# A change to a kernel

A Trainium2 kernel in Tile. Each change is traced through the code before it is run; then its result is given, and at the end why.

## The inputs

From the reference program:

~~~python
D_MODEL = 1024
BATCH = 1
SEQ = 256
DEPTH = 1
PLE_DIM = 256
DIFF_HEADS = 4
DIFF_HEAD_DIM = 64
DIFF_WIDTH = DIFF_HEADS * 2 * DIFF_HEAD_DIM
MOBA_HEADS = 8
MOBA_HEAD_DIM = 64
MOBA_WIDTH = MOBA_HEADS * MOBA_HEAD_DIM
MOBA_BLOCK = 256
MOBA_TOPK = 3
ROT_DIM = 16
ROPE_THETA = 500000.0
Q_CHUNK = 128
N_BRANCHES = 2
IN_COLS = 4 * DIFF_WIDTH + 4 * MOBA_WIDTH + N_BRANCHES * D_MODEL
EPS = 1e-6
SUBLN_EPS = 1e-5
D_MIX = D_MODEL
HEAD_DIM = 64
NSA_HEADS = 8
NSA_KV_HEADS = 2
NSA_WIDTH = NSA_HEADS * HEAD_DIM
KV_W = NSA_KV_HEADS * HEAD_DIM
CONV_GROUPS = 8
CONV_WIDTH = D_MIX - NSA_WIDTH
CONV_K = 3
CMP_BLK = 32
CMP_STRIDE = 16
SEL_BLK = 64
SEL_TOPN = 8
WINDOW = 512
Q_BLK = 64
FORCE_SCORE = 1e4
REL_BUCKETS = 32
REL_MAX_DIST = 128
PEER_HEADS = 8
PEER_NKEYS = 128
PEER_EXPERTS = PEER_NKEYS * PEER_NKEYS
PEER_QDIM = 128
PEER_TOPK = 16
PEER_CHUNK = 128
IN_COLS_2 = sum(IN_SIZES)
SPLIT_POINTS = tuple(int(v) for v in np.cumsum(IN_SIZES)[:-1])
def setup_inputs(seed=0):
    out = dict(first_inputs(seed))
    for name, value in second_inputs(seed + 1).items():
        if name != "x":
            out[name + "_2"] = value
    return out
def setup_inputs(seed=0):
    import zlib
    import numpy as np
    out = dict(_drawn_inputs(seed))
    spreads = {}
    factors = {'norm_g': 4.678,
     'lambda_k1': 6.171,
     'lambda_q2': 6.301,
     'lambda_k2': 2.765,
     'subln_g': 8.0,
     'ln_ffn_g_2': 4.019,
     'cmp_pe_k_2': 8.0,
     'cmp_pe_v_2': 3.416,
     'norm_attn_g_2': 4.507,
     'norm_conv_g_2': 4.831}
    for name, (base, spread) in spreads.items():
        noise = np.random.default_rng([zlib.crc32(name.encode()), seed]).standard_normal(out[name].shape)
        drawn = base * np.exp(spread * noise) if base else spread * noise
        out[name] = __import__('jax').numpy.asarray(drawn.astype(out[name].dtype))
    for name, factor in factors.items():
        out[name] = (out[name] * factor).astype(out[name].dtype)
    return out
~~~

## The kernel

This version passes the check below. Parts that the changes do not touch are left out, as marked.

~~~python
import math
from contextlib import ExitStack
import numpy as np
import concourse.bass as bass
import concourse.tile as tile
from concourse import mybir
from concourse._compat import with_exitstack
F32 = mybir.dt.float32
F32R = mybir.dt.float32r
U32 = mybir.dt.uint32
AF = mybir.ActivationFunctionType
OP = mybir.AluOpType
AX = mybir.AxisListType
PSUM = bass.MemoryType.PSUM
DRAM = bass.MemoryType.DRAM
P = 128
S = 256
D = 1024
NT = 2
KD = 8
BIG = 1e30
LAM0 = 0.8 - 0.6 * math.exp(-0.3 * 0)
C_ID = 0
C_MASK = C_ID + 128
C_COS = C_MASK + 256
C_SIN = C_COS + 32
C_IOTA = C_SIN + 32
C_I16 = C_IOTA + 128
C_TOK = C_I16 + 16
C_BLK = C_TOK + 1
C_ROW = C_BLK + 8
C_END = C_ROW + 1
def _bucket(dist):
    n = np.maximum(dist, 0)
    r = np.log(np.maximum(n, 1).astype(np.float32) / np.float32(16)) / np.float32(math.log(8.0))
    large = 16 + (r * np.float32(16)).astype(np.int32)
    return np.where(n < 16, n, np.minimum(large, 31))
# ... lines 38 to 63 left out
G_NORM, G_MIX, G_FFN = 0, 8, 16
G_NA, G_NC = 24, 28
G_CONV = 32
G_BM = 44
G_SUB = G_BM + 48
G_PE = G_SUB + 1
G_END = G_PE + 32
R_FG, R_LNF, R_C, R_LAM = 0, 1024, 2048, 3072
R_END = 3072 + 256
SLOT = [0, 4, 1, 5, 2, 6, 3, 7]
def _chunk(w):
    k = w.shape[0] // P
    return w.reshape(k, P, w.shape[1]).transpose(1, 0, 2)
def _prep(a):
# ... lines 78 to 126 left out
    o["keys"] = kb.reshape(P, 8, 2 * P)
    o["u"] = a["peer_u_2"][0].reshape(P, P, KD, P).transpose(1, 3, 2, 0)
    o["v"] = a["peer_v_2"][0].reshape(P, P, D).transpose(1, 0, 2)
    o["cst"], o["oh"] = _consts()
    return {k: np.ascontiguousarray(v, np.float32) for k, v in o.items()}
class Even:
    def __init__(self, pool):
        self.pool = pool
    def tile(self, shape, dtype, **kw):
        n = int(np.prod(shape[1:]))
        if n % 16 == 0:
            return self.pool.tile(shape, dtype, **kw)
        t = self.pool.tile([shape[0], -(-n // 16) * 16], dtype, **kw)[:, :n]
        if len(shape) == 2:
            return t
        names = "abc"[:len(shape) - 1]
        return t.rearrange(f"p ({' '.join(names)}) -> p {' '.join(names)}", **dict(zip(names, shape[1:])))
@with_exitstack
def tile_block(ctx, tc, d, out, NK=40, CONV="0.2 0.2 1.1 1.1 1.2", K1=4, M0=7, MR=65, ML=8, MQ=40, WB=3, NTAIL=3, WARM=7):
    nc = tc.nc
    V, A, G, T = nc.vector, nc.scalar, nc.gpsimd, nc.tensor
    uid = [0]
    def nm(s):
        uid[0] += 1
        return f"{s}_{uid[0]}"
    const = Even(ctx.enter_context(tc.tile_pool(name="const", bufs=1)))
    wp = Even(ctx.enter_context(tc.tile_pool(name="wp", bufs=3)))
    dram = ctx.enter_context(tc.tile_pool(name="dram", bufs=1, space=DRAM))
    psum = ctx.enter_context(tc.tile_pool(name="psum", bufs=1, space=PSUM))
    def gp():
        return psum.tile([P, 512], F32, name=nm("pg"), tag="pg", bufs=3)
    def sp():
        return psum.tile([P, 512], F32, name=nm("sc"), tag="sc", bufs=3)
    po_n = [0]
    def op_():
        po_n[0] += 1
        return psum.tile([P, 512], F32, name=nm("po"), tag=f"po{po_n[0] % 2}", bufs=1)
    def oa_():
        return psum.tile([P, 512], F32, name=nm("po"), tag="po0", bufs=1)
    ga_n = [0]
    def ga_():
        ga_n[0] += 1
        if ga_n[0] % 4 == 0:
            return psum.tile([P, 512], F32, name=nm("pg"), tag="po1", bufs=1)
        return gp()
    outer = ExitStack()
    xp = Even(outer.enter_context(tc.tile_pool(name="xp", bufs=1)))
    small = outer.enter_context(tc.tile_pool(name="small", bufs=3))
    x = xp.tile([P, NT, D], F32, name="x")
    cst = const.tile([P, C_END], F32, name="cst")
    cols = const.tile([P, G_END], F32, name="cols")
# ... lines 178 to 180 left out
    nc.scalar.dma_start(cols, d["cols"])
    ident = cst[:, C_ID:C_ID + P]
    maskD = cst[:, C_MASK:C_MASK + 2 * P]
    ones = const.tile([P, 1], F32, name="ones")
    V.memset(ones, 1.0)
    edge = ctx.enter_context(tc.tile_pool(name="edge", bufs=1, side="right"))
    mhalf = edge.tile([P, 24], F32, name="mhalf")
    V.memset(mhalf, -0.5)
    modc = const.tile([P, 48], F32, name="modc")
    hThi = const.tile([P, KD, S], F32R, name="hThi")
    hTlo = const.tile([P, KD, S], F32R, name="hTlo")
    gt_d = dram.tile([2, D], F32, name="gt_d")
    g1_d = dram.tile([P, P, P], F32, name="g1_d")
    g_flat = g1_d.rearrange("i j (t o) -> (i j t) o", o=1)
    cB = xp.tile([P, D], F32, name="cB")
    gt1B = xp.tile([P, D], F32, name="gt1B")
    bias = xp.tile([P, 8, S], F32, name="bias")
    r1 = xp.tile([P, 32], F32, name="r1")
    z_ = bias[:, 0, :]
    V.memset(z_, 0.0)
    for _ in range(WARM):
        T.matmul(op_()[:, 0:S], z_[:, 0:P], z_, start=True, stop=True)
    def keep_warm(n, bank):
        t = bank()
        for _ in range(n):
            tc.keep_in_program_order(T.matmul(t[:, 0:S], ident, maskD, start=True, stop=True))
    def rsq(out_ap, ss, n, eps, pool=None):
        w = ss.shape[-1]
        t = (pool or small).tile([P, 8], F32, name=nm("rv"), tag="rv")
        G.tensor_scalar(t[:, :w], ss, 1.0 / n, eps, op0=OP.mult, op1=OP.add)
        G.tensor_tensor(out_ap, t[:, :w], mhalf[:, :w], op=OP.pow)
    def split(src, hi, lo, lo_eng=None):
        A.activation(hi, src, AF.Copy)
        (lo_eng or V).tensor_tensor(lo, src, hi.bitcast(F32), op=OP.subtract)
    mod_rate = [M0, 0, MR]
    wt_n, mod_pool, mod_left = [0], [], [ML]
    def wtile(src, n=1024, lo_eng=None, parts=1):
        f = wp.tile([P, 1024], F32, name=nm("wf"), tag="wf", bufs=4)
        nc.sync.dma_start(f[:, :n], src)
        h = wp.tile([P, 1024], F32R, name=nm("wh"), tag="wh", bufs=3)
        l = wp.tile([P, 1024], F32R, name=nm("wl"), tag="wl", bufs=3)
        for i in range(parts):
            c_ = slice(i * n // parts, (i + 1) * n // parts)
            split(f[:, c_], h[:, c_], l[:, c_], lo_eng)
        wt_n[0] += 1
        if mod_pool and len(mod_order) > mod_left[0] and (wt_n[0] - mod_rate[0]) * mod_rate[2] >= 100 * (49 - mod_rate[1] - len(mod_order)):
            mod_step(mod_pool[0])
        return h, l
    def mm3(dst, lh, ll, k, tt, h, l, first, last):
        t = slice(tt * P, tt * P + P)
        c = 0
        for p in dst if isinstance(dst, list) else [dst]:
            w = h.shape[-1] // len(dst) if isinstance(dst, list) else h.shape[-1]
            p, hh, l_ = p[:, :w], h[:, c:c + w], l[:, c:c + w]
            T.matmul(p, lh[:, k, t], hh, start=first, stop=False)
            T.matmul(p, lh[:, k, t], l_, start=False, stop=False)
            T.matmul(p, ll[:, k, t], hh, start=False, stop=last)
            c += w
    def gemm_nat(pst, src, lh, ll, nk=KD, n=512, last=True, w0=None):
        for kp in range(nk // 2):
            h, l = w0 if w0 and kp == 0 else wtile(src[:, 2 * kp:2 * kp + 2, :].rearrange("p a b -> p (a b)"), 2 * n)
            for kk in range(2):
                k = 2 * kp + kk
                o = slice(n * kk, n * kk + n)
                for tt in range(NT):
                    mm3(pst[tt], lh, ll, k, tt, h[:, o], l[:, o], k == 0, last and k == nk - 1)
    def pieces(n, g):
        for tt in range(NT):
            ps = g[tt] if isinstance(g[tt], list) else [g[tt]]
            w = 512 // len(ps)
            for i, p in enumerate(ps):
                c = 512 * n + w * i
                yield tt, n + i, n == 1 and i == len(ps) - 1, p[:, :w], slice(c, c + w)
    def gemm_tail(pst, src, lh, ll, k0, nk, first, last):
        ws = [wtile(src[:, 2 * kp:2 * kp + 2, :].rearrange("p a b -> p (a b)")) for kp in range(2)]
        for tt in range(NT):
            for i, p in enumerate(pst[tt] if isinstance(pst[tt], list) else [pst[tt]]):
                w = 512 // (len(pst[tt]) if isinstance(pst[tt], list) else 1)
                for kk in range(4):
                    h, l = ws[kk // 2]
                    o = slice(512 * (kk % 2) + w * i, 512 * (kk % 2) + w * i + w)
                    mm3(p, lh, ll, k0 + kk, tt, h[:, o], l[:, o], first and kk == 0, last and kk == 3)
    def gemm_T(pst, src, lo_eng=None, parts=1):
        for kp in range(KD // 2):
            h, l = wtile(src[:, 2 * kp:2 * kp + 2, :].rearrange("p a b -> p (a b)"), lo_eng=lo_eng, parts=parts)
            for kk in range(2):
                k = 2 * kp + kk
                for b in range(4):
                    o = slice(512 * kk + 128 * b, 512 * kk + 128 * b + 128)
                    dst = pst[b // 2][:, (b % 2) * S:(b % 2) * S + S]
                    T.matmul(dst, h[:, o], hThi[:, k, :], start=(k == 0 and b % 2 == 0), stop=False,
                             skip_group_check=True)
                    T.matmul(dst, h[:, o], hTlo[:, k, :], start=False, stop=False, skip_group_check=True)
                    T.matmul(dst, l[:, o], hThi[:, k, :], start=False, stop=(k == KD - 1 and b % 2 == 1),
                             skip_group_check=True)
    def transpose_rows(tp, src, nk, emit, step=3, between=None):
        for g0 in range(0, nk // 2, step):
            ks = range(g0, min(g0 + step, nk // 2))
            ts = {k2: tp() for k2 in ks}
            for tt in range(NT):
                for k2 in ks:
                    for kk in range(2):
                        k = 2 * k2 + kk
                        T.transpose(ts[k2][:, kk * S + tt * P:kk * S + tt * P + P], src(tt)[:, k * P:k * P + P], ident)
                if between and g0 == 0:
                    between(tt)
            for k2 in ks:
                for kk in range(2):
                    emit(2 * k2 + kk, ts[k2][:, kk * S:kk * S + S])
    def emit_scaled(hi, lo, sc_of):
        def f(k, p):
            s = sc_of(k)
            A.activation(hi[:, k, :], p, AF.Copy, scale=s)
            V.scalar_tensor_tensor(lo[:, k, :], p, s, hi[:, k, :].bitcast(F32), op0=OP.mult, op1=OP.subtract)
        return f
    def emit_affine(pool, ca, cb):
        def f(k, p):
            t = pool.tile([P, S], F32, name=nm("hf"), tag="hf", bufs=2)
            A.activation(t, p, AF.Identity, scale=modc[:, ca + k:ca + k + 1], bias=modc[:, cb + k:cb + k + 1])
            V.tensor_copy(hThi[:, k, :], t)
            V.tensor_tensor(hTlo[:, k, :], t, hThi[:, k, :].bitcast(F32), op=OP.subtract)
        return f
    def norm_T(pool, src, tt, ca, cb, tag="hf"):
        t_ = slice(tt * P, tt * P + P)
        for g0 in range(0, KD, 4):
            ts = sp()
            hf = pool.tile([P, 4, P], F32, name=nm("hf"), tag=tag, bufs=2)
            for kk in range(4):
                k = g0 + kk
                T.transpose(ts[:, kk * P:kk * P + P], src[:, k * P:k * P + P], ident)
            for kk in range(4):
                k = g0 + kk
                A.activation(hf[:, kk, :], ts[:, kk * P:kk * P + P], AF.Identity, scale=modc[:, ca + k:ca + k + 1],
                             bias=modc[:, cb + k:cb + k + 1])
            V.tensor_copy(hThi[:, g0:g0 + 4, t_], hf)
            V.tensor_tensor(hTlo[:, g0:g0 + 4, t_], hf, hThi[:, g0:g0 + 4, t_].bitcast(F32), op=OP.subtract)
    mod_order = [*range(8, 16), *range(0, 8), *range(16, 24), *range(32, 40), *range(24, 32), *range(40, 48)]
    def mod_step(wk):
        j = mod_order.pop(0)
        w = wk.tile([P, D], F32, name=nm("wm"), tag="wm", bufs=WB)
        tc.keep_in_program_order(nc.sync.dma_start(w, d["w_mod"][j]))
        tc.keep_in_program_order(
            V.scalar_tensor_tensor(w, w, 0.5, cB, op0=OP.mult, op1=OP.mult, accum_out=modc[:, j:j + 1]))
        if j % 8 == 7:
            mod_done(j - 7)
    def mod_done(lo):
        m = modc[:, lo:lo + 8]
        V.tensor_tensor(m, m, cols[:, G_BM + lo:G_BM + lo + 8], op=OP.add)
        if lo in (8, 32):
            gcol = G_MIX if lo == 8 else G_FFN
            V.scalar_tensor_tensor(m, m, 1.0, cols[:, gcol:gcol + 8], op0=OP.add, op1=OP.mult)
        if lo in (16, 40):
            nc.gpsimd.dma_start(gt_d[int(lo == 40)].rearrange("(k p) -> p k", p=P), m)
            if lo == 16:
                nc.gpsimd.dma_start(gt1B, gt_d[0:1, :].broadcast_to([P, D]))
    with ExitStack() as sa:
        pa = Even(sa.enter_context(tc.tile_pool(name="pa", bufs=1)))
        wk = Even(sa.enter_context(tc.tile_pool(name="wk", bufs=2)))
        w0 = wtile(d["w_in"][0][:, 0:2, :].rearrange("p a b -> p (a b)"), parts=2)
        first = iter([sp, sp, sp, oa_])
        transpose_rows(lambda: next(first)(), lambda tt: x[:, tt, :], KD,
                       emit_scaled(hThi, hTlo, lambda k: cols[:, G_NORM + k:G_NORM + k + 1]), 4)
        st = pa.tile([P, 8], F32, name="st")
        sq = wk.tile([P, D], F32, name="sq", tag="sq", bufs=1)
        r = pa.tile([P, NT], F32, name="r")
        rq = pa.tile([P, NT], F32, name="rq")
        rh = pa.tile([P, NT], F32, name="rh")
        def norm_x():
            nc.sync.dma_start(cst[:, P:C_END], d["cst"][:, P:C_END])
            for tt in range(NT):
                A.activation(sq, x[:, tt, :], AF.Square, accum_out=st[:, tt:tt + 1])
            rsq(r, st[:, 0:2], D, 1e-6)
            V.tensor_scalar(rq, r, -0.125, None, op0=OP.mult)
            V.tensor_scalar(rh, r, 0.5, None, op0=OP.mult)
        fg = pa.tile([P, D], F32, name="fg")
        lam = pa.tile([P, 4], F32, name="lam")
        nlam = pa.tile([P, 1], F32, name="nlam")
        def late_loads():
            rows = wk.tile([P, 256], F32, name="rows", tag="nat", bufs=2)
            tc.keep_in_program_order(nc.sync.dma_start(rows, d["rows"][0:1, R_LAM:R_LAM + 256].broadcast_to([P, 256])))
            tc.keep_in_program_order(nc.sync.dma_start(cB, d["rows"][0:1, R_C:R_C + D].broadcast_to([P, D])))
            lt = wk.tile([P, 128], F32, name="lt", tag="jk")
            V.scalar_tensor_tensor(lt[:, 0:64], rows[:, 0:64], 1.0, rows[:, 64:128], op0=OP.mult, op1=OP.mult,
# ... lines 364 to 370 left out
            V.scalar_tensor_tensor(cB, sq, 1.0, cB, op0=OP.add, op1=OP.mult)
            mod_pool.append(wk)
        def proj(ci, consume):
            g = [ga_() for _ in range(NT)]
            gemm_nat(g, d["w_in"][ci], hThi, hTlo, w0=None if ci else w0)
            if ci == 0:
                norm_x()
            for tt in range(NT):
                consume(tt, g[tt])
        cs = cst[:, C_COS:C_COS + 32].rearrange("p (t e) -> p t e", t=NT)
        sn = cst[:, C_SIN:C_SIN + 32].rearrange("p (t e) -> p t e", t=NT)
        def rope(nat, tt):
            v = nat[:, tt, :].rearrange("p (h e) -> p h e", e=64)
            t1 = wk.tile([P, 8, 16], F32, name=nm("t1"), tag="t1")
            t2 = wk.tile([P, 8, 16], F32, name=nm("t2"), tag="t2")
            b = lambda a: a[:, tt, None, :].to_broadcast([P, 8, a.shape[-1]])
            V.tensor_tensor(t1, v[:, :, 0:16], b(cs), op=OP.mult)
            V.tensor_tensor(t2[:, :, 0:8], v[:, :, 8:16], b(sn[:, :, 0:8]), op=OP.mult)
            V.tensor_tensor(t2[:, :, 8:16], v[:, :, 0:8], b(sn[:, :, 8:16]), op=OP.mult)
            V.tensor_tensor(v[:, :, 0:16], t1, t2, op=OP.add)
        def qk(ci, scl, emit):
            nat = wk.tile([P, NT, 512], F32, name=nm("nat"), tag="nat", bufs=2)
            def c(tt, g):
                A.activation(nat[:, tt, :], g, AF.Copy, scale=scl[:, tt:tt + 1])
                rope(nat, tt)
            proj(ci, c)
            transpose_rows(sp, lambda tt: nat[:, tt, :], 4, emit)
        def qk_pair(ci, name):
            t = pa.tile([P, 3, 4, S], F32, name=name, tag="big", bufs=2)
            G.memset(t[64:128, 0], 0.0)
            G.memset(t[0:64, 1], 0.0)
            def eq(k, p):
                A.activation(t[0:64, 0, k, :], p[0:64, :], AF.Copy)
                V.tensor_copy(t[64:128, 1, k, :], p[64:128, :])
            def ek(k, p):
                A.activation(t[:, 2, k, :], p, AF.Copy)
            qk(ci, rq, eq)
            qk(ci + 1, r, ek)
            return t
        def scores(t, j, tt, sums, j0):
            nk = (tt + 1) * P
            s = sp()
            pm = wk.tile([P, 2, S], F32, name=nm("pm"), tag="pm", bufs=3)
            mn = small.tile([P, 2], F32, name=nm("mn"), tag="mn")
# ... lines 415 to 425 left out
        def transp_p(srcs, tt):
            t = sp()
            n = len(srcs) * (tt + 1)
            for i in range(n):
                s_, kk = srcs[i // (tt + 1)], i % (tt + 1)
                T.transpose(t[:, i * P:i * P + P], s_[:, kk * P:kk * P + P], ident)
            w = wk.tile([P, 4, P], F32, name=nm("wT"), tag="wT", bufs=2)
            A.activation(w[:, :n, :], t[:, :n * P].rearrange("p (a b) -> p a b", b=P), AF.Copy)
            return w
        def rel_bias():
            oh = pa.tile([33, 384], F32, name="oh")
            nc.gpsimd.dma_start(oh, d["oh"])
            rel = pa.tile([33, 8], F32, name="rel")
            nc.gpsimd.dma_start(rel, d["rel"])
            e8 = dram.tile([8, 384], F32, name="e8")
            er = dram.tile([P, 8, 384], F32, name="er")
            t = op_()
            T.matmul(t[0:8, :384], rel, oh, start=True, stop=True)
            e_ = pa.tile([8, 384], F32, name="e_")
# ... lines 445 to 451 left out
        dv = pa.tile([P, NT, 512], F32, name="dv")
        proj(2, lambda tt, g: A.activation(dv[:, tt, :], g, AF.Copy, scale=r[:, tt:tt + 1]))
        oan = pa.tile([P, NT, 512], F32, name="oan")
        ca = pa.tile([P, NT, 4], F32, name="ca")
        for tt in range(NT):
            sums = small.tile([P, 8], F32, name=nm("sums"), tag="sums")
            po = oa_()
            nk = (tt + 1) * P
            for h in range(4):
                pm = scores(dqk, h, tt, sums, 2 * h)
                rs = small.tile([P, 2], F32, name=nm("rs"), tag="rs")
# ... lines 463 to 471 left out
            ss = small.tile([P, 4], F32, name=nm("ss"), tag="ss")
            for h in range(4):
                jk = wk.tile([P, P], F32, name=nm("jk"), tag="jk")
# ... lines 475 to 479 left out
        mv = pa.tile([P, NT, 4, 2, P], F32, name="mv")
        G.memset(mv, 0.0)
        def mv_c(tt, g):
            gv = g.rearrange("p (j m e) -> p j m e", j=4, m=2)
            for m in range(2):
                A.activation(mv[:, tt, :, m, 64 * m:64 * m + 64], gv[:, :, m, :], AF.Copy, scale=r[:, tt:tt + 1])
        proj(5, mv_c)
        rel_bias()
        obn = pa.tile([P, NT, 512], F32, name="obn")
        for tt in range(NT):
            sums = small.tile([P, 8], F32, name=nm("sums"), tag="sums")
# ... lines 491 to 498 left out
            rs = small.tile([P, 8], F32, name=nm("rs8"), tag="rs8")
# ... lines 500 to 504 left out
        def silu_gate(tt, g, dst):
            th = wk.tile([P, 512], F32, name=nm("th"), tag="th")
            A.activation(th, g, AF.Tanh, scale=rh[:, tt:tt + 1])
            V.scalar_tensor_tensor(th, th, 1.0, g, op0=OP.add, op1=OP.mult)
            G.tensor_tensor(dst[:, tt, :], dst[:, tt, :], th, op=OP.mult)
        def diff_gate(tt, g):
            silu_gate(tt, g, oan)
            V.tensor_tensor(oan[:, tt, :].rearrange("p (h e) -> p h e", e=P),
                            oan[:, tt, :].rearrange("p (h e) -> p h e", e=P),
                            ca[:, tt, :, None].to_broadcast([P, 4, P]), op=OP.mult)
        proj(6, diff_gate)
        proj(7, lambda tt, g: silu_gate(tt, g, obn))
        obhi = pa.tile([P, 8, S], F32R, name="obhi")
        oblo = pa.tile([P, 8, S], F32R, name="oblo")
        subc = pa.tile([P, 1], F32, name="subc")
        V.tensor_scalar(subc, cols[:, G_SUB:G_SUB + 1], 0.5 * (1.0 - LAM0), None, op0=OP.mult)
        half = pa.tile([P, 1], F32, name="half")
        V.memset(half, 0.5)
        tc.keep_in_program_order(nc.sync.dma_start(fg, d["rows"][0:1, R_FG:R_FG + D].broadcast_to([P, D])))
        pT = pa.tile([P, 2, S], F32, name="pT")
        nc.gpsimd.dma_start(pT, d["pT"])
        pThi = pa.tile([P, 2, S], F32R, name="pThi")
        pTlo = pa.tile([P, 2, S], F32R, name="pTlo")
        split(pT, pThi, pTlo)
        ple = pa.tile([P, NT, D], F32, name="ple")
        def ple_half(n):
            g = [ga_() for _ in range(NT)]
            gemm_nat(g, d["w_ple"][n], pThi, pTlo, nk=2)
            for tt in range(NT):
                A.activation(ple[:, tt, n * 512:n * 512 + 512], g[tt], AF.Copy)
        sg = [pa.tile([P, NT, D], F32, name=f"sg{a_}", tag="big", bufs=2) for a_ in range(2)]
# ... lines 536 to 567 left out
        s1 = pa.tile([P, NT, 3], F32, name="s1")
        s2 = pa.tile([P, NT, 3], F32, name="s2")
        y = sg[0]
        r12 = pa.tile([P, NT], F32, name="r12")
        sv = pa.tile([P, NT, 3, 2], F32, name="sv")
        for n in range(2):
# ... lines 574 to 583 left out
            for tt, i, last, p, c_ in pieces(n, g):
                xs = x[:, tt, c_]
                w = xs.shape[-1]
                th = wk.tile([P, 512], F32, name=nm("th"), tag="th")[:, :w]
# ... lines 588 to 596 left out
                if last:
                    v3 = small.tile([P, 1], F32, name=nm("v3"), tag="v3")
# ... lines 599 to 609 left out
        for tt in range(NT):
# ... lines 611 to 613 left out
    def zero_gates(zero, n):
        return nc.gpsimd.dma_start(g1_d.rearrange("i j t -> i (j t)")[:, 1024 * n:1024 * n + 1024].rearrange("i (a b) -> i a b", b=512),
                                   zero[:, None, :].to_broadcast([P, 2, 512]))
    with ExitStack() as sb:
        pb = Even(sb.enter_context(tc.tile_pool(name="pb", bufs=1)))
        wk = Even(sb.enter_context(tc.tile_pool(name="wkb", bufs=2)))
        cw1 = pb.tile([P, 2, 16, 64], F32, name="cw1")
        cw2 = pb.tile([P, 256], F32, name="cw2")
        zero = pb.tile([P, 512], F32, name="zero")
        G.memset(zero, 0.0)
        def proj_T(ci, consume):
            g = [gp(), gp()]
            gemm_T(g, d["w_in2"][ci])
            for b in range(4):
                consume(b, g[b // 2][:, (b % 2) * S:(b % 2) * S + S])
        vp = pb.tile([P, NT, 2, 2, P], F32, name="vp")
        G.memset(vp, 0.0)
        gate = pb.tile([P, NT, 24], F32, name="gate")
# ... lines 632 to 635 left out
        for tt in range(NT):
# ... lines 637 to 643 left out
        for tt in range(NT):
# ... lines 645 to 649 left out
        kvT = pb.tile([P, 4, S], F32, name="kvT")
# ... lines 651 to 656 left out
        qT = pb.tile([P, 4, S], F32, name="qT")
        proj_T(1, lambda b, p: A.activation(qT[:, b, :], p, AF.Copy, scale=-0.125))
        qp = pb.tile([P, 2, 4, S], F32, name="qp")
# ... lines 660 to 663 left out
        blk = pb.tile([P, 2, 16, 32], F32, name="blk")
        for i in range(2):
            V.tensor_copy(blk[:, i, :, 30], cols[:, G_PE + 16 * i:G_PE + 16 * i + 16])
            for b in range(2):
                src = kvT[64 * b:64 * b + 64, i, :].rearrange("p (n jj jp) -> p jp jj n", jj=8, jp=2)
                for jp in range(2):
                    for hf in range(2):
# ... lines 671 to 673 left out
                        else:
                            A.activation(dst, src[:, jp, :, hf:hf + 15], AF.Copy)
        t = sp()
        for i in range(2):
            for j in range(16):
                T.matmul(t[0:31, 64 * i:64 * i + 64], blk[:, i, j, 0:31], cw1[:, i, j, :], start=(j == 0), stop=(j == 15))
        pcs = pb.tile([32, P], F32, name="pcs")
        V.tensor_copy(pcs[0:31, :], t[0:31, 0:P])
        t = sp()
        T.transpose(t[:, 0:31], pcs[0:31, :], ident[0:31, 0:31])
        ga = pb.tile([P, 32], F32, name="ga")
        gb = pb.tile([P, 30], F32, name="gb")
# ... lines 686 to 693 left out
        gl = pb.tile([P, 30], F32, name="gl")
        V.tensor_scalar(gl, gb, 0.5, None, op0=OP.mult)
        t = sp()
        for b in range(2):
            T.matmul(t[:, 16 * b:16 * b + 15], cw2[0:64, P * b:P * b + P], gl[0:64, 15 * b:15 * b + 15],
                     start=True, stop=True)
        kcb = pb.tile([P, 2, 16], F32, name="kcb")
        V.memset(kcb, 0.0)
        V.tensor_copy(kcb[:, :, 0:15], t[:, 0:32].rearrange("p (b n) -> p b n", b=2)[:, :, 0:15])
        rep = pb.tile([P, 4, 2, 16], F32, name="rep")
        V.memset(rep, 0.0)
        for b in range(2):
            V.tensor_copy(rep[64:128, :, b, 0:15], gl[64:128, None, 15 * b:15 * b + 15].to_broadcast([64, 4, 15]))
        t = sp()
        T.matmul(t[:, 0:64], rep[64:128].rearrange("p j b n -> p (j b n)"), cw2[64:128, 0:64], start=True, stop=True)
        vcn = pb.tile([P, 64], F32, name="vcn")
        V.tensor_copy(vcn, t[:, 0:64])
        vbd = pb.tile([P, 8, 64], F32, name="vbd")
        V.tensor_tensor(vbd, vcn[:, None, :].to_broadcast([P, 8, 64]),
                        cst[:, C_BLK:C_BLK + 8][:, :, None].to_broadcast([P, 8, 64]), op=OP.mult)
        cbias = pb.tile([P, NT, 8, 16], F32, name="cbias")
# ... lines 715 to 717 left out
        cp = pb.tile([P, NT, 8, 16], F32, name="cp")
        s = sp()
        for tt in range(NT):
            for j in range(4):
# ... lines 722 to 726 left out
        cm = pb.tile([P, NT, 8], F32, name="cm")
        V.tensor_reduce(cm, cp, axis=AX.X, op=OP.min)
        for tt in range(NT):
            V.tensor_tensor(cp[:, tt], cp[:, tt], cm[:, tt, :, None].to_broadcast([P, 8, 16]), op=OP.subtract)
        A.activation(cp, cp, AF.Exp, scale=-1.0)
        csm = pb.tile([P, NT, 8], F32, name="csm")
        V.tensor_reduce(csm, cp, axis=AX.X, op=OP.add)
        g3 = gate.rearrange("p t (h c) -> p t c h", c=3)
        c0 = pb.tile([P, NT, 8], F32, name="c0")
# ... lines 736 to 738 left out
        oa = pb.tile([P, NT, 512], F32, name="oa")
        h64 = lambda a: a.rearrange("p (h e) -> p h e", e=64)
        for tt in range(NT):
            t = sp()
            T.transpose(t[:, 0:P], cp[:, tt].rearrange("p h n -> p (h n)"), ident)
            ct = wk.tile([P, P], F32, name=nm("ct"), tag="ct")
            V.tensor_copy(ct, t[:, 0:P])
            po = op_()
            T.matmul(po, ct, vbd.rearrange("p h e -> p (h e)"), start=True, stop=True)
            V.tensor_tensor(h64(oa[:, tt, :]), h64(po), c0[:, tt, :, None].to_broadcast([P, 8, 64]), op=OP.mult)
        mxhi = pb.tile([P, KD, S], F32R, name="mxhi")
        mxlo = pb.tile([P, KD, S], F32R, name="mxlo")
        zc = pb.tile([P, 4, S], F32, name="zc")
        z = pb.tile([P, 4, S + 2], F32, name="z")
        yc = pb.tile([P, 4, S], F32, name="yc")
        G.memset(z[:, :, 0:2], 0.0)
        def conv_0():
            proj_T(2, lambda b, p: A.activation(zc[:, b, :], p, AF.Copy))
        def conv_1():
            proj_T(3, lambda b, p: V.tensor_tensor(z[:, b, 2:], zc[:, b, :], p, op=OP.mult))
        def conv_2():
            for b in range(4):
                w_ = lambda k: cols[:, G_CONV + 3 * b + k:G_CONV + 3 * b + k + 1]
                G.tensor_scalar(yc[:, b, :], z[:, b, 0:S], w_(0), None, op0=OP.mult)
                for k in (1, 2):
                    V.scalar_tensor_tensor(yc[:, b, :], z[:, b, k:k + S], w_(k), yc[:, b, :], op0=OP.mult, op1=OP.add)
        def conv_3():
            proj_T(4, lambda b, p: V.tensor_tensor(yc[:, b, :], yc[:, b, :], p, op=OP.mult))
        def conv_4():
            A.activation(zc, yc, AF.Square)
            t = sp()
            V.tensor_tensor(zc[:, 0:2, :], zc[:, 0:2, :], zc[:, 2:4, :], op=OP.add)
            V.tensor_tensor(zc[:, 0, :], zc[:, 0, :], zc[:, 1, :], op=OP.add)
            for tt in range(NT):
                T.matmul(t[:, tt:tt + 1], zc[:, 0, tt * P:tt * P + P], ones, start=True, stop=True)
            sc = pb.tile([P, NT], F32, name="sc")
            V.tensor_copy(sc, t[:, 0:NT])
            rc = pb.tile([P, NT], F32, name="rc")
            rsq(rc, sc, 512, 1e-6)
            rcb = sp()[:, 0:S]
            for tt in range(NT):
                T.transpose(rcb[:, tt * P:tt * P + P], rc[:, tt:tt + 1].to_broadcast([P, P]), ident)
            for b in range(4):
                s_ = cols[:, G_NC + b:G_NC + b + 1]
# ... lines 783 to 787 left out
        for tt in range(NT):
            nk = (tt + 1) * P
            sums = small.tile([P, 8, 2], F32, name=nm("sm2"), tag="sm2")
            po = [op_(), op_()]
            for j in range(4):
                mn = small.tile([P, 2, 2], F32, name=nm("mn2"), tag="mn2")
                for b in range(2):
                    h = 2 * j + b
                    s = sp()
                    for w in range(2):
                        T.matmul(s[:, w * S:w * S + nk], qp[:, b, j, tt * P:tt * P + P], kvT[:, 2 + w, 0:nk],
                                 start=True, stop=True)
                    pm = wk.tile([P, 2, S], F32, name=nm("pm"), tag="pm", bufs=4)
                    for w in range(2):
# ... lines 802 to 804 left out
                        A.activation(pm[:, w, :nk], pm[:, w, :nk], AF.Exp, bias=mn[:, b, w:w + 1], scale=-1.0,
                                     accum_out=sums[:, h, w:w + 1])
                    t = sp()
                    n = 2 * (tt + 1)
                    for i in range(n):
                        w, kk = divmod(i, tt + 1)
                        T.transpose(t[:, i * P:i * P + P], pm[:, w, kk * P:kk * P + P], ident)
                    wt = wk.tile([P, 4, P], F32, name=nm("wT"), tag="wT", bufs=4)
                    (A.copy if b else V.tensor_copy)(wt[:, :n, :], t[:, :n * P].rearrange("p (a b) -> p a b", b=P))
                    for w in range(2):
                        for kk in range(tt + 1):
                            T.matmul(po[w][:, j * P:j * P + P], wt[:, w * (tt + 1) + kk, :], vp[:, kk, w, b, :],
                                     start=(b == 0 and kk == 0), stop=(b == 1 and kk == tt))
                for k, at in enumerate(CONV.split()):
                    if at == f"{tt}.{j}":
                        conv[k]()
                for n in range(2):
                    tc.keep_in_program_order(zero_gates(zero, 8 * tt + 2 * j + n))
            cf = small.tile([P, 8, 2], F32, name=nm("cf"), tag="cf")
            V.reciprocal(cf, sums)
            V.tensor_tensor(cf, cf, gate[:, tt, :].rearrange("p (h c) -> p h c", c=3)[:, :, 1:3], op=OP.mult)
            for w in range(2):
                tm = wk.tile([P, 512], F32, name=nm("tm"), tag="tm")
                V.tensor_tensor(h64(tm), h64(po[w]), cf[:, :, w:w + 1].to_broadcast([P, 8, 64]), op=OP.mult)
                V.tensor_tensor(oa[:, tt, :], oa[:, tt, :], tm, op=OP.add)
        for k, at in enumerate(CONV.split()):
            if at == "e":
                conv[k]()
        ra = pb.tile([P, NT], F32, name="ra")
        sa_ = pb.tile([P, NT], F32, name="sa_")
        for tt in range(NT):
            jk = wk.tile([P, 512], F32, name=nm("tm"), tag="tm")
            A.activation(jk, oa[:, tt, :], AF.Square, accum_out=sa_[:, tt:tt + 1])
            rsq(ra[:, tt:tt + 1], sa_[:, tt:tt + 1], 512, 1e-6)
            V.tensor_scalar(oa[:, tt, :], oa[:, tt, :], ra[:, tt:tt + 1], None, op0=OP.mult)
        transpose_rows(sp, lambda tt: oa[:, tt, :], 4,
                       emit_scaled(mxhi, mxlo, lambda k: cols[:, G_NA + k:G_NA + k + 1]))
        y = pb.tile([P, NT, D], F32, name="y")
        s1 = pb.tile([P, NT, 3], F32, name="s1b")
        sv = pb.tile([P, NT, 3], F32, name="svb")
        rn = pb.tile([P, NT], F32, name="rn")
        while mod_order:
            mod_step(wk)
        mod_pool.clear()
        g2 = [[gp(), gp()], [op_(), [op_(), gp()]]]
        for n in range(2):
            gemm_nat(g2[n], d["w_out2"][n][:, K1:K1 + 4, :], mxhi[:, K1:K1 + 4, :], mxlo[:, K1:K1 + 4, :], nk=4, last=False)
        for n in range(2):
            c_ = slice(n * 512, n * 512 + 512)
            gemm_tail(g2[n], d["w_out2"][n][:, 4 - K1:8 - K1, :], mxhi, mxlo, 4 - K1, KD, False, True)
            for tt, i, last, p, c_ in pieces(n, g2[n]):
                xs = x[:, tt, c_]
                tm = wk.tile([P, 512], F32, name=nm("tm"), tag="tm")[:, :xs.shape[-1]]
# ... lines 858 to 862 left out
                if last:
                    G.tensor_tensor(rn[:, tt:tt + 1], sv[:, tt, i:i + 1], mhalf[:, 0:1], op=OP.pow)
                    V.tensor_scalar(y[:, tt, 0:512], x[:, tt, 0:512], rn[:, tt:tt + 1], None, op0=OP.mult)
                    A.activation(y[:, tt, 512:1024], x[:, tt, 512:1024], AF.Copy, scale=rn[:, tt:tt + 1])
        keep_warm(4, sp)
        transpose_rows(sp, lambda tt: y[:, tt, :], KD, emit_affine(wk, 32, 24), between=lambda tt: keep_warm(3 - 2 * tt, sp))
        mod_pool.clear()
        x2_d = dram.tile([P, NT, D], F32, name="x2_d")
        nc.scalar.dma_start(x2_d, x)
    outer.close()
    with ExitStack() as sc_:
        pc = Even(sc_.enter_context(tc.tile_pool(name="pc", bufs=1)))
        act_d = dram.tile([P - NK, P, S], F32, name="act_d")
        iT = pc.tile([P, 2, P], F32, name="iT")
        gTh = pc.tile([P, P], F32R, name="gTh")
        gTl = pc.tile([P, P], F32, name="gTl")
        gb = pc.tile([P, P, P], F32, name="gb")
        ixr = pc.tile([P, 8, 16], U32, name="ixr")
        gtr = pc.tile([P, 8, 16], F32, name="gtr")
        po_ = Even(sc_.enter_context(tc.tile_pool(name="poh", bufs=1, side="right")))
# ... lines 883 to 886 left out
        for i in range(P // 4):
            order.append((a_ if a_ and (i + 1) * na // (P // 4) > i * na // (P // 4) else b_).pop(0))
        vseq = [g4 + k for g4 in order for k in range(4)]
        assert sorted(vseq) == list(range(P))
        def u_load(i):
            f = wp.tile([P, 1024], F32, name=nm("wf"), tag="wf", bufs=4)
            nc.sync.dma_start(f, d["u"][i].rearrange("p a b -> p (a b)") if i < P else d["v"][vseq[i - P]])
            h = wp.tile([P, 1024], F32R, name=nm("wh"), tag="wh", bufs=3)
            A.activation(h, f, AF.Copy)
            return f, h
        def u_low(f, h):
            l = wp.tile([P, 1024], F32R, name=nm("wl"), tag="wl", bufs=3)
            V.tensor_tensor(l, f, h.bitcast(F32), op=OP.subtract)
            return h, l
        def u_mm(h, l):
            p = sp()[:, 0:S]
            for k in range(KD):
                o = slice(k * P, k * P + P)
                T.matmul(p, h[:, o], hThi[:, k, :], start=(k == 0), stop=False)
                T.matmul(p, h[:, o], hTlo[:, k, :], start=False, stop=False)
                T.matmul(p, l[:, o], hThi[:, k, :], start=False, stop=(k == KD - 1))
            return p
        kept = []
        def u_act(i, p):
            if i >= P - NK:
                A.activation(kept[0][:, i - P + NK, :], p, AF.Gelu_apprx_tanh)
                return
            a_ = pc.tile([P, S], F32, name=nm("act"), tag="act", bufs=2)
            A.activation(a_, p, AF.Gelu_apprx_tanh)
            nc.scalar.dma_start(act_d[i], a_)
        sr = ExitStack()
        pr = Even(sr.enter_context(tc.tile_pool(name="pr", bufs=1, side="right")))
        rk = Even(sr.enter_context(tc.tile_pool(name="rk", bufs=2, side="right")))
        keys = pr.tile([P, 8, 2 * P], F32, name="keys")
        nc.scalar.dma_start(keys, d["keys"])
        pq = pr.tile([P, 8, S], F32, name="pq")
        sco = pr.tile([P, NT, 8, 2, P], F32, name="sco")
        for n in range(2):
            g = [gp(), gp()] if n else [op_(), op_()]
            gemm_T(g, d["wq"][n], V, 2 - n)
            for b in range(2):
                A.activation(pq[:, 4 * n + 2 * b:4 * n + 2 * b + 2, :], g[b].rearrange("p (a t) -> p a t", a=2), AF.Copy)
        for tt in (1, 0):
# ... lines 930 to 940 left out
        NC = 4 * 16 + 12 * 4
        SYNC = mybir.DependencyInfo(mybir.DependencyClass.Sync, mybir.DependencyReason.DATA)
        def top16(src, vv, ii, tag, w):
            V.max(vv[:, 0:8], src)
            V.max_index(ii[:, 0:8], vv[:, 0:8], src)
            t2 = rk.tile([P, w], F32, name=nm(tag), tag=tag)
            V.match_replace(t2, vv[:, 0:8], src, -3e38)
            V.max(vv[:, 8:16], t2)
            V.max_index(ii[:, 8:16], vv[:, 8:16], t2)
        scat = {}
        def scatter(h):
            for j in range(16):
                q_ = nc.gpsimd.indirect_dma_start(g_flat, bass.IndirectOffsetOnAxis(ap=ixr[:, h, j:j + 1], axis=0),
                                                  gtr[:, h, j:j + 1], None, compute_op=OP.add).ins
                prev = scat.get(h - 1, [])
                for o_ in prev:
                    tc.add_manual_dep(q_, o_.name, SYNC, reason="a head after the one before")
                tc.declare_no_dep(q_, group="scat", keep=prev, reason="other cells")
                tc.add_to_no_dep_group("scat", q_)
                tc.stamp_issue_order_token(q_, "gates")
                scat.setdefault(h, []).append(q_)
        def turn(sel):
            t = gp()[:, 0:384].rearrange("p (i t) -> p i t", i=3)
            for i in range(3):
                T.transpose(t[:, i, :], sel[:, i].rearrange("p h s -> p (h s)"), ident)
            A.activation(iT, t[:, 0:2], AF.Copy)
            A.activation(gTh, t[:, 2, :], AF.Copy)
            V.tensor_tensor(gTl, t[:, 2, :], gTh.bitcast(F32), op=OP.subtract)
            done.append(0)
        def route(tt, heads, sel):
            n = len(heads)
            H = slice(heads[0], heads[0] + n)
            vals = rk.tile([P, 8, 2, 16], F32, name=nm("vals"), tag="vals", bufs=1)
            idx = rk.tile([P, 8, 2, 16], U32, name=nm("idx"), tag="idx", bufs=1)
            tv = rk.tile([P, 8, 16], F32, name=nm("tv"), tag="tv")
            ti = rk.tile([P, 8, 16], U32, name=nm("ti"), tag="ti", bufs=1)
            te = rk.tile([P, 8, 16], F32, name=nm("te"), tag="te")
            idf = rk.tile([P, 8, 2, 16], F32, name=nm("idf"), tag="idf", bufs=1)
            ab = rk.tile([P, 2, 8, 16], U32, name=nm("ab"), tag="ab", bufs=1)
            abf = rk.tile([P, 2, 8, 16], F32, name=nm("abf"), tag="abf", bufs=1)
            cand = rk.tile([P, 8, NC], F32, name=nm("cand"), tag="cand", bufs=1)
            def half(k, p_):
                top16(sco[:, tt, heads[k], p_, :], vals[:, k, p_, :], idx[:, k, p_, :], "mr", P)
            def sums(k0, m):
                for a0, na_, nb in ((0, 4, 16), (4, 12, 4)):
                    V.tensor_tensor(cand[:, k0:k0 + m, 16 * a0:16 * a0 + na_ * nb].rearrange("p k (a b) -> p k a b", b=nb),
                                    vals[:, k0:k0 + m, 0, a0:a0 + na_, None].to_broadcast([P, m, na_, nb]),
                                    vals[:, k0:k0 + m, 1, None, 0:nb].to_broadcast([P, m, na_, nb]), op=OP.add)
            def both(k):
                top16(cand[:, k, :], tv[:, k, :], ti[:, k, :], "mc", NC)
            def places():
                V.tensor_tensor(te[:, :n], tv[:, :n], tv[:, :n, 0:1].to_broadcast([P, n, 16]), op=OP.subtract)
                V.tensor_copy(idf[:, :n], idx[:, :n])
                V.tensor_scalar(ab[:, 0, :n], ti[:, :n], 4, None, op0=OP.logical_shift_right)
                V.tensor_scalar(ab[:, 1, :n], ti[:, :n], 2, None, op0=OP.logical_shift_right)
                V.scalar_tensor_tensor(abf[:, 0, :n], ab[:, 1, :n], -12.0, ab[:, 0, :n], op0=OP.add, op1=OP.max)
                V.tensor_scalar(abf[:, 1, :n], abf[:, 0, :n], 4.0, 48.0, op0=OP.mult, op1=OP.add)
                V.scalar_tensor_tensor(abf[:, 1, :n], abf[:, 0, :n], 16.0, abf[:, 1, :n], op0=OP.mult, op1=OP.min)
                V.tensor_tensor(abf[:, 1, :n], ti[:, :n], abf[:, 1, :n], op=OP.subtract)
                later.append(lambda: A.activation(te[:, :n], te[:, :n], AF.Exp))
            def pick(p_, k0, m):
                k_ = slice(k0, k0 + m)
                e_ = rk.tile([P, 4, 16, 16], F32, name=nm("eq"), tag="eq")[:, :m]
                V.tensor_tensor(e_, abf[:, p_, k_, :, None].to_broadcast([P, m, 16, 16]),
                                i16[:, None, None, :].to_broadcast([P, m, 16, 16]), op=OP.is_equal)
                V.tensor_tensor(e_, e_, idf[:, k_, p_, None, :].to_broadcast([P, m, 16, 16]), op=OP.mult)
                V.tensor_reduce(sel[:, p_, heads[0] + k0:heads[0] + k0 + m, :], e_, axis=AX.X, op=OP.add)
            def share():
                zs = rk.tile([P, 8], F32, name=nm("zs"), tag="zs")
# ... lines 1010 to 1016 left out
                f = rk.tile([P, 8, 16], F32, name=nm("cf"), tag="cf", bufs=1)
# ... lines 1018 to 1037 left out
        def g_prep(t4):
            t_ = slice(4 * t4, 4 * t4 + 4)
            oh = [po_.tile([P, 4, P], F32R if i == 0 else F32, name=nm("oh"), tag=f"oh{i}", bufs=2) for i in range(2)]
            for i, o in enumerate(oh):
                V.tensor_tensor(o, iota[:, None, :].to_broadcast([P, 4, P]),
                                iT[:, i, t_, None].to_broadcast([P, 4, P]), op=OP.is_equal)
            gates.append(lambda: g_gate(t4, oh))
        def g_gate(t4, oh):
            b = po_.tile([P, 4, 2, P], F32R, name=nm("ohg"), tag="ohg", bufs=2)
            for q_ in range(4):
                for i, g_ in enumerate((gTh.bitcast(F32), gTl)):
                    A.activation(b[:, q_, i, :], oh[1][:, q_, :], AF.Copy, scale=g_[:, 4 * t4 + q_:4 * t4 + q_ + 1])
            later.append(lambda: g_mm(t4, oh[0], b))
        def g_mm(t4, o, b):
            for q0 in (0, 2):
                pt = ga_().rearrange("p (t c i) -> p t c i", t=2, c=2)
                for q_ in range(2):
                    T.matmul(pt[:, q_].rearrange("p c i -> p (c i)"), o[:, q0 + q_, :],
                             b[:, q0 + q_].rearrange("p c i -> p (c i)"), start=True, stop=True)
                later.append(lambda pt=pt, t=4 * t4 + q0: V.tensor_reduce(
                    gb[:, :, t:t + 2], pt.rearrange("p t c i -> p i t c"), axis=AX.X, op=OP.add))
# ... lines 1059 to 1062 left out
        def g_load():
            if g_todo:
                i2 = g_todo.pop(0)
                g_ = pw.tile([P, 4, P], F32, name=nm("gl"), tag="gl", bufs=3)
                q_ = nc.gpsimd.dma_start(g_, g1_d[:, i2:i2 + 4, :]).ins
                keep = scat[7] if not gls and i2 == vseq[0] else []
                for o_ in keep:
                    tc.add_manual_dep(q_, o_.name, SYNC, reason="all gates are in")
                tc.declare_no_dep(q_, group="scat", keep=keep, reason="the first load waited for all")
                tc.stamp_issue_order_token(q_, "gates")
                gls.update((i2 + k, g_[:, k, :]) for k in range(4))
        def a_load():
            if a_todo:
                i2 = a_todo.pop(0)
                a_ = pw.tile([P, 2, S], F32, name=nm("actl"), tag="actl", bufs=3)
                q_ = nc.gpsimd.dma_start(a_, act_d[i2:i2 + 2].rearrange("i p t -> p i t")).ins
                tc.stamp_issue_order_token(q_, "gates")
                acts.update((i2 + k, a_[:, k, :]) for k in range(2))
        def w_mul(i2):
            w = pw.tile([P, S], F32, name=nm("w"), tag="w", bufs=2)
            a_ = acts.pop(i2) if i2 < P - NK else kept[0][:, i2 - P + NK, :]
            V.tensor_tensor(w[:, 0:P], a_[:, 0:P], gb[:, i2, :], op=OP.mult)
            V.tensor_tensor(w[:, P:S], a_[:, P:S], gls.pop(i2), op=OP.mult)
            ws[i2] = w
            if i2 < P - NK and i2 % 2:
                a_load()
            if i2 % 4 == 3:
                g_load()
        def w_split(i2):
            wh = pw.tile([P, S], F32R, name=nm("wwh"), tag="wwh", bufs=3)
            wl = pw.tile([P, S], F32R, name=nm("wwl"), tag="wwl", bufs=3)
            split(ws.pop(i2), wh, wl)
            wts[i2] = (wh, wl)
        def w_step():
            if not ws and wq_:
                w_mul(wq_.pop(0))
            if ws:
                k = next(iter(ws))
                if wq_:
                    w_mul(wq_.pop(0))
                w_split(k)
        prep = [u_low(*u_load(0)), u_low(*u_load(1))]
        done = []
        sel1 = pr.tile([P, 2, 8, 16], F32, name="sel1")
        sel0 = pr.tile([P, 3, 8, 16], F32, name="sel0")
# ... lines 1108 to 1113 left out
        for i in range(P):
# ... lines 1115 to 1138 left out
            if nxt is None and pw is None and done:
                sr.close()
                pk = Even(sg_.enter_context(tc.tile_pool(name="pk", bufs=1)))
                kept.append(pk.tile([P, NK, S], F32, name="kept"))
                pw = Even(sg_.enter_context(tc.tile_pool(name="pw", bufs=1, side="right")))
# ... lines 1144 to 1150 left out
        def v_mm(tt, n, h, l, wh, wl, first, last):
            t_ = slice(tt * P, tt * P + P)
            c_ = slice(512 * n, 512 * n + 512)
            T.matmul(pO[tt][n], wh[:, t_], h[:, c_], start=first, stop=False)
            T.matmul(pO[tt][n], wh[:, t_], l[:, c_], start=False, stop=False)
            T.matmul(pO[tt][n], wl[:, t_], h[:, c_], start=False, stop=last)
# ... lines 1157 to 1172 left out
        for i in range(4):
            f = wp.tile([P, 1024], F32, name=nm("wf"), tag="wf", bufs=4)
# ... lines 1175 to 1179 left out
        jk = pw.tile([P, 512], F32, name="jkf")
        st = pw.tile([P, NT, 2], F32, name="stf")
        rf = pw.tile([P, NT], F32, name="rf")
        root = 1.0 / math.sqrt(D)
        def bank(tt, n, ks):
            for k in ks:
                v_mm(tt, n, *tail[k], False, k == NTAIL - 1)
        def resid(tt, n):
            y, p = yf[tt], pO[tt][n]
            c_ = slice(512 * n, 512 * n + 512)
            V.tensor_tensor(p, p, gt2[:, c_], op=OP.mult)
            V.tensor_tensor(y[:, c_], p, y[:, c_], op=OP.add)
            A.activation(jk, y[:, c_], AF.Square, scale=root, accum_out=st[:, tt, n:n + 1])
        def mean(tt, i):
            V.tensor_scalar(st[:, tt, i:i + 1], st[:, tt, i:i + 1], st[:, tt, i - 1:i] if i else 1e-6, None, op0=OP.add)
        def root_(tt, i):
            G.tensor_tensor(rf[:, tt:tt + 1], st[:, tt, i:i + 1], mhalf[:, 0:1], op=OP.pow)
        def gain(tt, n):
            c_ = slice(512 * n, 512 * n + 512)
            G.tensor_tensor(yf[tt][:, c_], yf[tt][:, c_], lnf[:, c_], op=OP.mult)
        def out_a(tt, n):
            c_ = slice(512 * n, 512 * n + 512)
            A.activation(yf[tt][:, c_], yf[tt][:, c_], AF.Copy, scale=rf[:, tt:tt + 1])
            nc.scalar.dma_start(out[tt * P:tt * P + P, c_], yf[tt][:, c_])
        def out_v(tt, n):
            c_ = slice(512 * n, 512 * n + 512)
            V.scalar_tensor_tensor(yf[tt][:, c_], yf[tt][:, c_], rf[:, tt:tt + 1], lnf[:, c_], op0=OP.mult, op1=OP.mult)
            nc.sync.dma_start(out[tt * P:tt * P + P, c_], yf[tt][:, c_])
# ... lines 1208 to 1230 left out
_OUTS = [((1, 256, 1024), "float32")]
def kernel(**inputs):
# ... lines 1233 to 1238 left out
    for name, a in _prep(inputs).items():
        arrays[f"in_{name}_dram"] = a
        aps[name] = nc.dram_tensor(f"in_{name}_dram", a.shape, _mybir.dt.from_np(a.dtype), kind="ExternalInput").ap()
    shape, dtype = _OUTS[0]
    out = nc.dram_tensor("out_0_dram", shape, _mybir.dt.from_np(np.dtype(dtype)), kind="ExternalOutput").ap()
# ... lines 1244 to 1248 left out
~~~

## The check

Each version is built for the chip and then run in the instruction-level simulator with its race detector on. The run must end, and the outputs must be finite and agree with the reference within bounds. A version can fail by a data race, a semaphore race, a deadlock, NaN or inf, wrong values, a read of memory that it has not written, or a refusal by the build. The simulator fills memory that was never written with NaN and refuses most reads of bytes that still belong to an earlier tile. Tile gives a tile its slot at its first write; tiles of one tag take their slots in the order in which the code first writes them, while other ready work may be reordered; a deadlock over slots is found when the kernel is built. The race detector takes semaphore waits and drains, with what follows from them, as order. Queue order serves between TensorE's matmuls and transposes, except in the row-tile case below; on another engine it does not order a compute instruction's write after an earlier compute instruction's read, whatever the distance. It also counts as data races, when nothing orders them, two engines on one PSUM bank and 32-partition quadrant, reads included; two matmuls from different row tiles of one tiling mode into one bank and quadrant; and two Pool instructions in which different Q7 cores both read or both write the same 16 partitions, the cores being counted from each operand's start partition. A wait on an engine's compute instruction covers its earlier compute instructions. Most reads of SBUF or PSUM bytes last written under another tensor's name are refused, padding included.

## Change 1, to the kernel above

~~~diff
--- before.py
+++ after.py
@@ -281,9 +281,11 @@
                 for k2 in ks:
                     for kk in range(2):
                         k = 2 * k2 + kk
-                        T.transpose(ts[k2][:, kk * S + tt * P:kk * S + tt * P + P], src(tt)[:, k * P:k * P + P], ident)
-                if between and g0 == 0:
-                    between(tt)
+                        i_ = T.transpose(ts[k2][:, kk * S + tt * P:kk * S + tt * P + P], src(tt)[:, k * P:k * P + P], ident)
+                        if between and g0 == 0:
+                            tc.keep_in_program_order(i_)
+                if between and g0 == tt == 0:
+                    between()
             for k2 in ks:
                 for kk in range(2):
                     emit(2 * k2 + kk, ts[k2][:, kk * S:kk * S + S])
@@ -865,7 +867,7 @@
                     V.tensor_scalar(y[:, tt, 0:512], x[:, tt, 0:512], rn[:, tt:tt + 1], None, op0=OP.mult)
                     A.activation(y[:, tt, 512:1024], x[:, tt, 512:1024], AF.Copy, scale=rn[:, tt:tt + 1])
         keep_warm(4, sp)
-        transpose_rows(sp, lambda tt: y[:, tt, :], KD, emit_affine(wk, 32, 24), between=lambda tt: keep_warm(3 - 2 * tt, sp))
+        transpose_rows(sp, lambda tt: y[:, tt, :], KD, emit_affine(wk, 32, 24), between=lambda: keep_warm(3, op_))
         mod_pool.clear()
         x2_d = dram.tile([P, NT, D], F32, name="x2_d")
         nc.scalar.dma_start(x2_d, x)
~~~

### Trace

1. Hunks in order.
 - Hunk 1, `transpose_rows`: the transpose result is named `i_`. When `between` is given and `g0 == 0`, it goes to `tc.keep_in_program_order(i_)`. `between()` takes no argument and is called only at `g0 == tt == 0`. Memory touched: the PSUM tag `sc` tiles in `ts`.
 - Hunk 2, the call at the end of the second block: `keep_warm(3 - 2 * tt, sp)` becomes `keep_warm(3, op_)`. This touches tag `po0` or `po1` (`bufs=1` each) and the counter `po_n`. The single extra matmul after tt=1 disappears.

2. Python side of hunk 1. `g0 == tt == 0` means g0 is 0 and tt is 0. The printed calls without `between` get `None`, so both new conditions are false for them. The only printed caller with `between` passes `lambda: keep_warm(3, op_)`, which matches `between()`. `op_` is defined beside `sp`, and `keep_warm` calls `bank()` once. `i_` shadows nothing used later in the function. `keep_in_program_order` already receives the results of `T.matmul`, `nc.sync.dma_start` and `V.scalar_tensor_tensor`. That `T.transpose` returns the same kind of object is not shown by any printed line, and nothing contradicts it.

3. Trips by hand. KD=8, so `range(0, 4, 3)` gives g0=0 with k2=0,1,2 and g0=3 with k2=3. At g0=0, tt=0, six transposes go into `ts[0..2]`, columns 0:128 and 256:384. Next come three matmuls of `[P, 256]` into a po tile, and then six transposes at tt=1 into columns 128:256 and 384:512. All twelve and the three matmuls are in the kept sequence, after the four matmuls of `keep_warm(4, sp)`. At g0=3 nothing is kept.

4. Can the `sc` slots deadlock under the new order? Three slots exist. `keep_warm(4, sp)` takes one, say A; `ts[0]` takes B, `ts[1]` takes C, and `ts[2]` needs A again. A's tile is accessed only by its four matmuls, which stand earlier in the kept order, so it is released. From there `ts[0..2]` hold all three slots until `emit`, which needs the tt=1 transposes. Those now stand behind the three warm matmuls. If these wanted an `sc` slot there would be a cycle, but `between=lambda: keep_warm(3, op_)` asks for a po slot instead. That closes the `sc` side. The g0=3 tile needs one `sc` slot, freed when an earlier tile's `emit` has run; it is not part of the kept chain.

5. Is the po slot free at that point? `g2 = [[gp(), gp()], [op_(), [op_(), gp()]]]` draws two po tiles, one of each parity. The next `op_()` therefore has the parity of `g2[1][0]`, whatever the count was. That tile is the tt=0, n=1 accumulator. Its matmuls are in `gemm_nat` and `gemm_tail`, and its consumers lie in the `pieces(n, g2[n])` loop, in left-out lines 858 to 862. These consumers come before `y[:, 0]`, which the kept tt=0 transposes read. None of that depends on a tt=1 transpose, on `emit`, or on the warm tile. No wait leads back, so the slot is released.

6. Could the kept order itself invert a dependency? Earlier kept work (`zero_gates`, `mod_step`, `keep_warm(4, sp)`) stands before these transposes in code and needs nothing of theirs. The tt=1 transposes need `y[:, 1]`, produced from `x`, `sv` and `rn` ahead of them. `mod_order` is drained by `while mod_order: mod_step(wk)` before `g2`, so no `mod_step` follows into the chain.

7. Operands and races. Warm matmuls read `ident` and `maskD`, both in `cst`, loaded long before and used in the passing `keep_warm`. The 256 fp32 columns are 1 KiB in one 2 KiB bank. Does `start=True` wipe live bits? The Trainium skill's PSUM page says the clear covers only that bank and the written quadrants; the transposes sit in `sc` banks, so nothing live is there. The previous readers of the po bank are other engines, and the slot release waits for them. The warm result is never read, so stale or unwritten columns are harmless.

8. What does the shifted `po_n` change later? In the third block `[op_(), op_()]` takes both tags in either parity, and its consumers are the printed `A.activation(pq...)`. `oa_` and `ga_` name their tags directly. `pO` is allocated in left-out lines; any `op_` there would swap tag, and the printed lines show no tile kept in po across it. No failure follows from what is printed.

9. Values: transposes write the same columns from the same sources, and the two `hThi`/`hTlo` writes in `emit_affine` are untouched. Dropping the tt=1 warm matmul removes no wait another instruction needs.

10. Weighing: no fault was found. The riskiest new access is the warm write into the po bank ahead of the kept tt=1 transposes, closed by the alternation in `op_` and the reads in the `pieces` loop before `y`. Residual doubt rests on the hidden po users and the return of `T.transpose`. The forecast is a pass.

Verdict before the run: it passes the check (chance of passing: 85 in 100).

### Result

The version passed the check. It also gave the right result on a Trainium2 chip.

## Why change 1 passed

A near version deadlocked:

~~~text
DeadlockException: Deadlock detected!
Tile sc_723_4001 (needed by I-4002, InstMatmult from kernel.py::206) is waiting for a slot of tag 'sc' of pool 'psum' (bufs=3); all of that tag's slots are held by sc_720_3992, sc_721_3993, sc_722_3994.
Tile wh_745_4177 (needed by I-4179, InstActivation from kernel.py::213) is waiting for a slot of tag 'wh' of pool 'wp' (bufs=3); all of that tag's slots are held by wh_736_4081, wh_739_4113, wh_742_4145.
Tile wf_758_4301 (needed by I-4302, InstDMACopy from kernel.py::219) is waiting for a slot of tag 'wf' of pool 'wp' (bufs=4); all of that tag's slots are held by wf_744_4175, wf_749_4211, wf_752_4241, wf_755_4271.
[cut]
~~~

From that version to this one:

~~~diff
--- before.py
+++ after.py
@@ -868,5 +868,5 @@
                     A.activation(y[:, tt, 512:1024], x[:, tt, 512:1024], AF.Copy, scale=rn[:, tt:tt + 1])
         keep_warm(4, sp)
-        transpose_rows(sp, lambda tt: y[:, tt, :], KD, emit_affine(wk, 32, 24), between=lambda: keep_warm(3, sp))
+        transpose_rows(sp, lambda tt: y[:, tt, :], KD, emit_affine(wk, 32, 24), between=lambda: keep_warm(3, op_))
         mod_pool.clear()
         x2_d = dram.tile([P, NT, D], F32, name="x2_d")
~~~

The tight place is the three warm matmuls that `between` puts between the tt=0 and tt=1 transposes. At `g0 == 0`, `ts = {k2: tp() for k2 in ks}` with `step=3` takes three tiles of tag `sc`, which has `bufs=3`. Each is released only after `emit` has read it, and `emit` needs the tt=1 transposes. The change also puts those transposes under `tc.keep_in_program_order(i_)`, behind the warm matmuls that `keep_warm` orders the same way. A warm tile from `sc` would therefore wait for tiles that cannot finish before it.

`between=lambda: keep_warm(3, op_)` keeps it right: the warm tile takes tag `po0` or `po1`, whose earlier accumulator is read out without any tt=1 transpose.

The near version differs only in `keep_warm(3, sp)`. Its message has `sc_723_4001`, needed by an `InstMatmult`, waiting while `sc_720_3992`, `sc_721_3993` and `sc_722_3994` hold all slots; these are likely the warm tile and `ts[0]` to `ts[2]`. The `wh` and `wf` lines are likely later work stalled behind it. That a tag's slots are shared is shown by the code and the message; that they are first written in code order is stated under the check.

The trace in hindsight. The forecast was right. Step 4 decided it: three `sc` slots held until `emit`, the tt=1 transposes behind the warm matmuls, and `op_` as the way out; the near version's message confirms the cycle it describes. Step 5 closes the other half, since the two `op_()` calls in `g2` use both tags and the readers come before `y`.

Steps 5 and 8 lean on left-out lines, the consumers of `g2` and the allocation of `pO`, and step 2 left open what `T.transpose` returns. The pass settles for this version that the build accepts `i_` and that the shifted `po_n` does no harm; the chip run gave the right result.

To carry over. When instructions are pinned in program order between the first and last writers of tiles that fill a PSUM tag, and those last writers are pinned behind them, check that no pinned instruction among them needs a new tile of that tag.
